# A change to a kernel

A Trainium2 kernel in raw Bass. Each change is traced through the code before it is run; then its result is given, and at the end why.

## The inputs

From the reference program:

~~~python
D_MODEL = 1024
BATCH = 1
SEQ = 512
DEPTH = 2
GRID_W = 64
CTX_LEN = 256
BRANCH = 256
MIX_WIDTH = 4 * BRANCH
CONV_K = 3
ATT_HEADS = 4
ATT_KV_HEADS = 2
HEAD_DIM = 64
ROPE_THETA = 10000.0
Q_BLOCK = 128
HG_HEADS = 4
HG_DK = BRANCH // HG_HEADS
HG_DV = BRANCH // HG_HEADS
HG_CHUNK = 64
FN_GROUPS = 4
FN_DIM = BRANCH // FN_GROUPS
EPS = 1e-6
IN_SPLITS = (256, 256, 256, 256,
             256, 128, 128, 256,
             256, 256, 256, 256, 256,
             256, 256)
IN_COLS = 3584
DEPTH_2 = 1
MEM_LEN = 256
ATTN_HEADS = 8
ATTN_KV_HEADS = 2
ATTN_HEAD_DIM = 64
ATTN_GROUP = ATTN_HEADS // ATTN_KV_HEADS
WINDOW = 128
ATTN_BLOCK = 128
DN_HEADS = 4
DN_HEAD_K = 128
DN_HEAD_V = 128
DN_CONV = 5
DN_CHUNK = 64
N_DIRS = 2
CROSS_HEADS = 4
CROSS_HEAD_DIM = D_MODEL // CROSS_HEADS
D_FF = -(-8 * D_MODEL // (3 * 256)) * 256
ATTN_WIDTH = ATTN_HEADS * ATTN_HEAD_DIM
DN_WIDTH = DN_HEADS * DN_HEAD_V
MIX_WIDTH_2 = ATTN_WIDTH + DN_WIDTH
_drawn_inputs = setup_inputs
def setup_inputs(seed=0):
    out = dict(first_inputs(seed))
    for name, value in second_inputs(seed + 1).items():
        if name != "x":
            out[name + "_2"] = value
    return out
def setup_inputs(seed=0):
    import zlib
    import numpy as np
    out = dict(_drawn_inputs(seed))
    spreads = {}
    factors = {'ctx': 6.41,
     'q_norm_g': 8.0,
     'k_norm_g': 8.0,
     'hgrn_lb': 4.22,
     'hgrn_norm_g': 2.711,
     'g_dn_out_2': 4.08,
     'attn_sink_2': 41.129,
     'g_mix_post_2': 3.407,
     'g_cross_pre_2': 4.478,
     'g_mem_2': 2.889,
     'g_cross_post_2': 12.92,
     'g_ffn_pre_2': 10.842,
     'g_ffn_post_2': 22.671}
    for name, (base, spread) in spreads.items():
        noise = np.random.default_rng([zlib.crc32(name.encode()), seed]).standard_normal(out[name].shape)
        drawn = base * np.exp(spread * noise) if base else spread * noise
        out[name] = __import__('jax').numpy.asarray(drawn.astype(out[name].dtype))
    for name, factor in factors.items():
        out[name] = (out[name] * factor).astype(out[name].dtype)
    return out
~~~

## The kernel

This version passes the check below. Parts that the changes do not touch are left out, as marked.

~~~python
from contextlib import ExitStack
import numpy as np
import concourse.bass as bass
from concourse import mybir
F32 = mybir.dt.float32
F32R = mybir.dt.float32r
I32 = mybir.dt.int32
ALU = mybir.AluOpType
ACT = mybir.ActivationFunctionType
AX = mybir.AxisListType
P = 128
D = 1024
KT = D // P
LAT, CTX = 512, 256
TOK = LAT + CTX
# ... lines 16 to 18 left out
DEPTH = 2
HD = 64
RING = 5
CHUNK = KT * P
LEVELS = 7
NEG = -1e30
HQ, HZ, FF, FB, HI, AQ, AK, AV, AZ, FU, FZ, CB, CZ, CC, CV = 0, 2, 4, 6, 8, 10, 12, 13, 14, 16, 18, 20, 22, 24, 26
NPROJ = 28
# ... lines 27 to 36 stand in the diff
        plan[name] = at
        at += n
    plan["end"] = at
    return plan
PLAN = chunk_plan()
# ... lines 42 to 49 stand in the diff
              ("out_2", KT, KT), ("cq", KT, KT), ("co", KT, KT), ("gu", 44, KT), ("down", 3 * KT, 22)]
    chunks, chunk_at, tile_at, c, t = {}, {}, {}, 0, 0
# ... lines 52 to 56 left out
def table(entries):
    at, out = 0, {}
    for name, n in entries:
        out[name] = (at, at + n)
# ... lines 61 to 67 stand in the diff
                         ("q_g", DEPTH), ("k_g", DEPTH), ("lb", 8), ("hg_g", DEPTH * 2), ("final_g", KT),
                         ("g_mix_pre", KT), ("conv2", 60), ("a_log", 8), ("dt_bias", 8), ("g_dn", 1), ("sink", 8),
                         ("g_mix_post", KT), ("g_cross_pre", KT), ("g_mem", KT), ("g_cross_post", KT),
                         ("g_ffn_pre", KT), ("g_ffn_post", KT)])
SPLIT_STREAM = [where(name, n) for name in SPLIT_CHUNKS for n in range(SPLIT_CHUNKS[name])]
def evacuation_plan():
    at, plan = 0, {}
# ... lines 75 to 85 left out
def build(nc, tokens, mem, positions, weights, const_d, const2_d, par_d, out):
    with ExitStack() as ctx:
        def sb(name, shape, dt=F32):
            return ctx.enter_context(nc.sbuf_tensor(name, shape, dt))
        def sem(name):
            return ctx.enter_context(nc.semaphore(name))
# ... lines 92 to 101 left out
        with ExitStack() as same_place:
            bufs = {n: same_place.enter_context(nc.sbuf_tensor(n, shape, F32)) for n, shape in shapes.items()}
        rounded_bufs = {n: sb(n + "_r", shape, F32R) for n, shape in shapes.items()}
        xn, proj, ring, const, work, scratch, state, qe_2, conv_tmp = bufs.values()
        def as_r(ap):
            return bass.AP(tensor=rounded_bufs[ap.tensor.name], offset=ap.offset, ap=ap.ap)
# ... lines 108 to 121 stand in the diff
        f_last = small[:, 160:166]
        row_max, neg_max, row_sum, row_inv = (small[:, 168 + 8 * n:176 + 8 * n] for n in range(4))
# ... lines 124 to 129 stand in the diff
        lf_b, a_b, e_b, m_b, ke_b, kt_b = (work[:, n] for n in range(6))
        v_tok = work[:, 6:8].rearrange("p j t -> p (j t)").rearrange("p (j c f) -> p j c f", j=2, c=NCH)
        k_tok = kt_b.rearrange("p (c f) -> p c f", c=NCH)
        def decay(u, l):
            if u % 2 == 0:
                return xn_t[:, l, :]
# ... lines 136 to 142 stand in the diff
        evacuated = sem("evacuated")
# ... lines 144 to 151 stand in the diff
        root_ready = sem("root_ready")
        scaled = sem("scaled")
# ... lines 154 to 164 left out
        qk_sq, qk_ms, qk_rt, qk_norm, qk_rot, qk_ready = (
            sem(n) for n in ("qk_sq", "qk_ms", "qk_rt", "qk_norm", "qk_rot", "qk_ready"))
# ... lines 167 to 196 left out
        probs = lambda m: xn[:, TOK * (m % 3):TOK * (m % 3) + TOK]
        probs_t = lambda m: xn[:, TOK * (3 + m % 2):TOK * (4 + m % 2)]
        ft_buf = scratch[:, 0:1024].rearrange("p (t f) -> p t f", t=NLAT)
# ... lines 200 to 208 stand in the diff
        def mix_lead(k):
            return (xn_t[:, 5, :], xn_t[:, 6, :], state_flat, xn_t[:, 0, :], xn_t[:, 7, :], work[:, 5, :],
                    conv_tmp[:, :], qe_2[:, :])[k]
        X_SPLITS = {"proj0": 0, "out0": KT, "proj1": KT + 1, "out1": 2 * KT + 1, "proj_2": 2 * KT + 2,
# ... lines 213 to 284 left out
            sem(n) for n in ("c_s", "c_max", "c_exp", "c_p", "c_pt_ps", "c_pt", "c_o_ps", "c_out"))
        ffn_ready = sem("ffn_ready")
# ... lines 287 to 302 stand in the diff
                    sp.wait_ge(chunk_used, turn * RING + (lead - RING + s + 1))
                    sp.dma_start(ring[:, s, :], weights[turn * RING + (lead + s)]).then_inc(landed[s], 16)
            for c in range(lead + turns * RING, PLAN["end"]):
                sp.wait_ge(chunk_used, c - RING + 1)
                sp.dma_start(ring[:, c % RING, :], weights[c]).then_inc(landed[c % RING], 16)
            sp.wait_ge(final_ready, KT)
            sp.dma_start(out, h[:, :, 0:LAT]).then_inc(stored, 16)
            sp.wait_ge(stored, 16)
        @block.gpsimd
        def _(pool):
            def link(ins):
                pool_count[0] += 1
                ins.then_inc(pool_chain, 1)
                pool.wait_ge(pool_chain, pool_count[0])
# ... lines 317 to 322 stand in the diff
                pool.tensor_copy(as_r(lead), src).then_inc(lead_ready, 1)
                pool.wait_ge(lead_ready, lead_count[0])
                pool.tensor_tensor(as_r(src), src, as_r(lead).bitcast(F32), ALU.subtract).then_inc(done, 1)
            def split_weights(stage, chunks=None):
                for n in chunks or range(SPLIT_CHUNKS[stage]):
                    c, m = where(stage, n), SPLIT_AT[stage] + n
                    pool.wait_ge(w_lead_ready, m + 1)
                    wt = ring[:, c % RING, :]
                    pool.tensor_tensor(as_r(wt), wt, as_r(w_lead[:, m % 2, :]).bitcast(F32), ALU.subtract).then_inc(w_split, 1)
# ... lines 332 to 340 left out
            def conv(ly):
                w = width(ly, CB)
                taps = prm["conv_w"].rearrange("p (l t j) -> p l t j", l=DEPTH, t=3)
                for j in range(2):
                    cb, cc, cv, cz, tmp = proj[:, CB + j, 0:w], proj[:, CC + j, 0:w], proj[:, CV + j, 0:w], proj[:, CZ + j, 0:w], conv_tmp[:, 0:w]
                    pool.wait_ge(evacuated, EVAC[f"proj{ly}"] + NPROJ)
# ... lines 347 to 370 left out
            def diagonal(ly, j):
                w = width(ly, HQ)
                u = ly * 4 + 2 * j + 1
                pool.wait_ge(lev_ready, LEVELS * (u + 1))
# ... lines 375 to 388 left out
            for s in range(NLAT):
                for l in range(LEVELS):
                    for d in range(2):
# ... lines 392 to 394 left out
                        elif l == 1:
                            pool.wait_ge(dn_t, 2 * (LEVELS * s) + d + 1)
# ... lines 397 to 419 left out
        def _(act):
# ... lines 421 to 430 left out
            def other(func):
                logs_loaded[0] = False
                return func
# ... lines 434 to 437 left out
            def square(n, k, src, w):
                if 8 * n + k >= 2:
                    act.wait_ge(sq_used, 8 * n + k - 1)
                act.activation(squares(n)[:, k % 2, 0:w], src, ACT.Square).then_inc(sq_ready, 1)
            def mean_root(n, w):
                logs_and_exps()
                act.wait_ge(sq_used, 8 * (n + 1))
                if n:
                    act.wait_ge(scaled, 8 * n)
                inverse_root(root[:, 0:w], pair_ps[:, 0:w], 1.0 / D, root_ready)
            def norm_root(n, src, w, source_ready):
                for k in range(KT):
# ... lines 450 to 461 stand in the diff
                act.activation(dst, wide_ps[:, g % 2, 0:w], func).then_inc(evacuated, 1)
                act.wait_ge(evacuated, g + 1)
            def weight_leads(stage, n, count=1):
                for i in range(n, n + count):
                    c, m = where(stage, i), SPLIT_AT[stage] + i
                    act.wait_ge(landed[c % RING], 16 * (c // RING + 1))
                    if m >= 2:
                        act.wait_ge(chunk_used, SPLIT_STREAM[m - 2] + 1)
                    act.activation(as_r(w_lead[:, m % 2, :]), ring[:, c % RING, :], ACT.Copy).then_inc(w_lead_ready, 1)
            def leads_after(stage, tile, following=None):
                n = SPLIT_CHUNKS[stage]
                step = 3 if stage == "down" else 1
                for i in range(step * tile + 2, step * tile + 2 + step):
                    if i < n:
                        weight_leads(stage, i)
# ... lines 477 to 483 stand in the diff
                        act.activation(xn_t[:, k, a:b], xn_t[:, k, a:b], ACT.Identity, bias=mod[:, ly, k, s:s + 1],
                                       scale=mod_scale[:, ly, k, s:s + 1]).then_inc(xn_ready, 1)
            def lower_bounds():
# ... lines 487 to 490 left out
                act.activation(lb_log, lb_log, ACT.Ln, bias=1.0).then_inc(lb_ready, 1)
            def softplus(u, j, d):
# ... lines 493 to 498 left out
                act.activation(e_b, e_b, ACT.Ln, bias=1.0).then_inc(hg_soft, 1)
            def hgrn_unit_start(ly, u, j, d):
                z = proj[:, (FF, FB)[d] + j, :]
                act.wait_ge(hg_lf, u + 1)
                bias = 0.0 if ly == 0 else lb_log1m[:, 2 * d + j:2 * d + j + 1]
                act.activation(z, m_b, ACT.Exp, bias=bias, scale=-1.0).then_inc(hg_k, 1)
                if ly == 1:
# ... lines 506 to 508 left out
                    act.activation(e_b, e_b, ACT.Ln, bias=1.0).then_inc(hg_abs, 1)
# ... lines 510 to 516 left out
            def level_decay(ly, u, l):
                w = TOK if ly == 0 else LAT
                act.wait_ge(lev_diff, 2 * (LEVELS * u + l + 1))
                act.activation(decay(u, l)[:, 0:w], decay(u, l)[:, 0:w], ACT.Exp).then_inc(lev_exp, 1)
            def keys_by_token(u):
                act.wait_ge(hg_kt_ps, u + 1)
                act.activation(kt_b, wide_ps[:, 0, 0:TOK], ACT.Copy).then_inc(hg_kt, 1)
# ... lines 524 to 533 left out
            def query_key_norm(ly, tile):
# ... lines 535 to 541 left out
                if step == 2:
                    act.wait_ge(qk_ms, m + 1)
                    if m:
                        act.wait_ge(qk_norm, m)
                    inverse_root(qk_root[:, 0:w], pair_ps[:, 0:w], 1.0 / HD, qk_rt)
            def attention(ly):
                act.wait_ge(vt_ps, 3 * ly + 3)
                act.activation(v_tok[:, 0], pair_ps[:, 0:TOK].rearrange("p (c f) -> p c f", c=NCH), ACT.Copy).then_inc(vt_ready, 1)
# ... lines 550 to 562 left out
            def probs_transposed(m, keys):
# ... lines 564 to 567 left out
                act.activation(probs_t(m)[:, a:b], pair_ps[:, a:b], ACT.Copy).then_inc(at_pt, 1)
            def fourier_step(ly, n):
                s, j, tt = ft_steps(ly)[n]
                m = FT0[ly] + n
                act.wait_ge(ft_a_ps, m + 1)
                if tt == 0 and (ly or s or j):
# ... lines 574 to 579 stand in the diff
                            if k == 0:
                                act.wait_ge(mem_landed, 16)
                            square(N_MEM, k, mem_x[:, k, :], CTX)
                    if ly and n == 4:
                        mean_root(N_MEM, CTX)
                    leads_after(f"out{ly}", n, "proj1" if ly == 0 else None)
                    g = EVAC[f"out{ly}"] + n
                    act.wait_ge(chunk_used, PLAN[f"out{ly}"] + n + 1)
# ... lines 588 to 601 left out
                    square_of_stream(ly, k, w)
                mean_root((N_LAYER1, N_FINAL)[ly], w)
# ... lines 604 to 629 stand in the diff
                    query_key_norm(ly, t)
                for j in range(2):
                    act.wait_ge(vt_ps, 3 * ly + j + 1)
                    act.activation(v_tok[:, j], duo_ps[:, 0:TOK].rearrange("p (c f) -> p c f", c=NCH), ACT.Copy).then_inc(vt_ready, 1)
# ... lines 634 to 664 left out
            act.wait_ge(chunk_used, PLAN["out1"] + KT)
            act.dma_start(const2, const2_d).then_inc(const2_landed, 16)
            act.wait_ge(hg_out, 4)
            act.wait_ge(chunk_used, PLAN["out1"] + KT)
            act.dma_start(pos_i, positions).then_inc(pos_landed, 16)
            def norm_leads(n, tiles=range(KT)):
                for k in tiles:
                    act.wait_ge(scaled, 8 * n + k + 1)
                    act.activation(as_r(lead_tile(k)[:, 0:LAT]), y_2[:, k, :], ACT.Copy).then_inc(norm_lead, 1)
# ... lines 674 to 679 left out
            for n in range(KT):
                g = EVAC["cv"] + n
                act.wait_ge(chunk_used, PLAN["cv"] + n + 1)
                act.activation(val_c[:, :, n * P:(n + 1) * P], wide_ps[:, g % 2, 0:2 * P].rearrange("p (t n) -> p t n", t=2),
                               ACT.Copy).then_inc(evacuated, 1)
# ... lines 685 to 732 left out
            for m in range(len(WIN) + 2):
# ... lines 734 to 743 left out
                act.activation(sink_e[:, one], prm["sink"][:, i + 4 * r:i + 4 * r + 1], ACT.Exp,
                               bias=neg_max2[:, one]).then_inc(w_exp, 1)
            for s in range(NLAT):
# ... lines 747 to 754 left out
                for l in range(1, LEVELS):
                    for d in range(2):
                        at = 2 * (6 * s + l - 1) + d
                        act.wait_ge(dn_y_ps, at + 1)
                        act.activation(dn(d, Y), dn_bank(d, 3), ACT.Copy).then_inc(dn_y, 1)
                for d in range(2):
                    act.wait_ge(dn_w_ps, 2 * s + d + 1)
                    act.activation(dn(d, WT), dn_bank(d, 0), ACT.Copy, scale=-1.0).then_inc(dn_w, 1)
                for d in range(2):
                    act.wait_ge(dn_v_ps, 2 * s + d + 1)
                    act.activation(dn(d, VN), dn_bank(d, 1), ACT.Copy).then_inc(dn_v, 1)
# ... lines 766 to 791 left out
            for m in range(len(CROSS) + 2):
                if m >= 2:
# ... lines 794 to 796 left out
                    act.activation(probs_t(m - 2)[:, 0:CTX], twin(m - 2)[:, 0:CTX], ACT.Copy).then_inc(c_pt, 1)
# ... lines 798 to 817 left out
        def _(dve):
            dve_count = [0]
            def link(ins):
                dve_count[0] += 1
# ... lines 822 to 835 stand in the diff
                dve.tensor_copy(as_r(lead), src).then_inc(x_lead, 1)
# ... lines 837 to 843 stand in the diff
                link(dve.tensor_scalar(lb_log1m, lb_log1m, -1.0, None, ALU.mult))
                link(dve.scalar_tensor_tensor(out=lb_log, in0=lb_e, scalar=0.0, in1=lb_log, op0=ALU.min, op1=ALU.subtract))
# ... lines 846 to 848 left out
            def hgrn_part(ly, u, j, d, part):
# ... lines 850 to 853 left out
                if part == 0:
                    dve.wait_ge(hg_soft, u + 1)
                    link(dve.scalar_tensor_tensor(out=lf_b, in0=z, scalar=0.0, in1=e_b, op0=ALU.min, op1=ALU.subtract))
                    dve.scalar_tensor_tensor(out=m_b, in0=z, scalar=0.0, in1=e_b, op0=ALU.max, op1=ALU.add).then_inc(hg_lf, 1)
                    if ly == 1:
                        dve.wait_ge(hg_lf, u + 1)
                        dve.tensor_scalar(lf_b, lf_b, lb_log1m[:, one:one + 1], None, ALU.add).then_inc(hg_lb, 1)
                if part == 1 and ly == 1:
                    dve.wait_ge(hg_abs, u - 3)
                    dve.scalar_tensor_tensor(out=lf_b, in0=lf_b, scalar=lb_log[:, one:one + 1], in1=e_b, op0=ALU.max,
                                             op1=ALU.add).then_inc(hg_lb, 1)
                    dve.wait_ge(hg_lb, 2 * (u - 4) + 2)
                if part in (1, 2):
                    if u:
                        dve.wait_ge(lev_diff, 2 * LEVELS * u)
# ... lines 869 to 873 left out
                        ins = dve.tensor_tensor_scan(dst, cst["ones"], src, 0.0, ALU.mult, ALU.add)
# ... lines 875 to 892 left out
                if 5 <= part < 5 + LEVELS:
# ... lines 894 to 896 left out
                    dve.wait_ge(lev_exp, LEVELS * u + l + 1)
# ... lines 898 to 945 left out
            def queries_keys(ly):
                for n, (t, w) in enumerate(qk_tiles(ly)):
# ... lines 948 to 950 left out
                    dve.scalar_tensor_tensor(out=x, in0=x, scalar=gain, in1=qk_root[:, 0:w], op0=ALU.mult,
                                             op1=ALU.mult).then_inc(qk_norm, 1)
                    dve.wait_ge(qk_rot, 3 * ly + n + 1)
                    link(dve.tensor_tensor(qk_turned[:, 0:LAT], duo_ps[:, 0:LAT], cst["sin"], ALU.mult))
                    link(dve.tensor_tensor(x[:, 0:LAT], x[:, 0:LAT], cst["cos"], ALU.mult))
                    dve.tensor_tensor(x[:, 0:LAT], x[:, 0:LAT], qk_turned[:, 0:LAT], ALU.add).then_inc(qk_ready, 1)
            def attention(ly):
                units = att_units(ly)
                for n in range(len(units) + 4):
# ... lines 960 to 973 left out
                    if n >= 4:
# ... lines 975 to 979 left out
                        dve.tensor_tensor(az, duo_ps[rows, 512 * (m % 2):512 * (m % 2) + CH], az, ALU.mult).then_inc(at_out, 1)
# ... lines 981 to 992 left out
            def residual(ly):
                w = width(ly, HQ)
                for n in range(KT):
                    dve.wait_ge(evacuated, EVAC[f"out{ly}"] + n + 1)
                    dve.tensor_tensor(h[:, n, 0:w], h[:, n, 0:w], resid[:, n % 2, 0:w], ALU.add).then_inc(h_ready, 1)
# ... lines 998 to 1001 left out
            for ly in range(DEPTH):
# ... lines 1003 to 1008 left out
                        split(xn_t[:, k - 2, :], lead_tile(k - 2))
# ... lines 1010 to 1015 stand in the diff
                        fourier(ly)
                    hgrn_part(ly, *units[0], part)
# ... lines 1018 to 1048 left out
            def scale_and_split(n, gain):
                for k in range(KT + 2):
# ... lines 1051 to 1053 left out
                    if k >= 2:
                        y, lead = y_2[:, k - 2, :], as_r(lead_tile(k - 2)[:, 0:LAT]).bitcast(F32)
                        dve.wait_ge(norm_lead, NORM_LEADS[n] + k - 1)
                        dve.tensor_tensor(as_r(y), y, lead, ALU.subtract).then_inc(x_split, 1)
# ... lines 1058 to 1066 left out
            def rope(n):
# ... lines 1068 to 1071 left out
                dve.tensor_tensor(x, x, t, ALU.add).then_inc(rp_ready, 1)
# ... lines 1073 to 1160 left out
            for s in range(NLAT):
# ... lines 1162 to 1165 left out
                for l in range(LEVELS):
                    for d in range(2):
                        at = 2 * (LEVELS * s + l) + d
# ... lines 1169 to 1214 left out
            for m in range(len(CROSS) + 4):
# ... lines 1216 to 1226 left out
                if m >= 4:
# ... lines 1228 to 1230 left out
                    dve.tensor_copy(o_c[:, 2 * hd:2 * hd + 2, c * CH:(c + 1) * CH],
                                    duo_ps[:, 512 * (n % 2):512 * (n % 2) + 256].rearrange("p (e t) -> p e t", e=2)).then_inc(c_out, 1)
# ... lines 1233 to 1242 left out
        def _(pe):
            def use_chunk(c):
                pe.wait_ge(landed[c % RING], 16 * (c // RING + 1))
                return ring[:, c % RING, :]
            def project(stage, tile, chunk, k_tiles, rhs, w, rhs_ready=None):
# ... lines 1248 to 1250 left out
                for k in range(k_tiles):
                    if k % KT == 0:
                        wt = use_chunk(chunk + k // KT)
# ... lines 1254 to 1258 left out
                    if k % KT == KT - 1 or k == k_tiles - 1:
                        last.then_inc(chunk_used, 1)
            def project_split(stage, tile, k_order, lead, rest, w, input_ready=None):
# ... lines 1262 to 1264 left out
                for n, k in enumerate(k_order):
                    if n % KT == 0:
                        at = tile * -(-len(k_order) // KT) + n // KT
# ... lines 1268 to 1278 left out
                    if n % KT == KT - 1 or n == len(k_order) - 1:
                        last.then_inc(chunk_used, 1)
            def after(before):
                return lambda n: pe.wait_ge(x_split, before + n + 1)
# ... lines 1283 to 1305 stand in the diff
                    last = pe.matmul(pair_ps[:, a:b], cst["ones"], squares(n)[:, k % 2, a:b], start=k == 0, stop=k == KT - 1)
                last.then_inc(sq_used, 1)
            def norm_sum(n, w):
                for k in range(KT):
                    norm_step(n, k, w)
# ... lines 1311 to 1326 left out
            def hgrn_unit(ly, u, j, d, following):
                if d == 0:
                    if j:
                        pe.wait_ge(hg_o, 2 * ly + j)
                    for a, b in pieces(width(ly, HQ)):
                        pe.matmul(pair_ps[:, a:b], zero[0:1, :], cst["cos"][0:1, 0:b - a], start=True, stop=False,
                                  skip_group_check=True)
                pe.wait_ge(lev_ready, LEVELS * (u + 1))
# ... lines 1335 to 1349 left out
                def values(n):
# ... lines 1351 to 1358 left out
                    for l in range(LEVELS):
                        last = pe.matmul(halves(o, 1 << l)[:, :, side, :], v_tok[:, j, c, rows],
                                         masked[:, m % 4, 64 * l:64 * l + 64], start=False, stop=l == LEVELS - 1,
                                         skip_group_check=True)
                    last.then_inc(sc_used, 1)
                    if n == len(tiles) - 1:
                        pe.matmul(pair_ps[:, c * CH:c * CH + 64], zero[0:1, :], cst["cos"][0:1, 0:64], start=False, stop=True,
                                  skip_group_check=True).then_inc(hg_o_ps, 1)
# ... lines 1367 to 1448 left out
            def fourier(ly):
                chunk = PLAN[f"dft{ly}"]
                m = FT0[ly]
                for s in (0, 1)[:2 - ly]:
# ... lines 1453 to 1455 left out
                    for j in range(2):
# ... lines 1457 to 1464 left out
                        for tt in range(n_t):
                            at = chunk + (tt if s == 0 else 0)
                            wt = use_chunk(at)
                            base = 0 if s == 0 else tt * 2 * size
                            for part in range(2):
                                last = pe.matmul(ft_bank(s, j)[:, 0:size], ft_buf[:, tt, part * P:(part + 1) * P],
                                                 wt[:, base + part * size:base + (part + 1) * size],
                                                 start=tt == 0 and part == 0, stop=tt == n_t - 1 and part == 1,
                                                 skip_group_check=True)
                            if j and (s == 0 or tt == n_t - 1):
                                last.then_inc(chunk_used, 1)
# ... lines 1476 to 1502 stand in the diff
                pe.wait_ge(vt_ready, 3 * ly + 2)
# ... lines 1504 to 1547 left out
            for n in range(KT):
                g = EVAC["cv"] + n
                pe.wait_ge(evacuated, g - 1)
                wt = use_chunk(PLAN["cv"] + n)
# ... lines 1552 to 1555 left out
                last.then_inc(chunk_used, 1)
# ... lines 1557 to 1575 left out
            wt = use_chunk(PLAN["ab_2"])
# ... lines 1577 to 1592 left out
                last = pe.transpose(duo_ps[:, c * CH:(c + 1) * CH], tile_2[:, AV2, c * CH:(c + 1) * CH], cst["ident"])
# ... lines 1594 to 1648 left out
                        pe.transpose(dn_bank(d, 0)[:, hd, :], tile_2[:, DK2 + hd, c * CH:(c + 1) * CH], cst["ident"])
                    for hd in range(4):
                        last = pe.transpose(dn_bank(d, 1)[:, hd, :], tile_2[:, DV2 + hd, c * CH:(c + 1) * CH], cst["ident"])
# ... lines 1652 to 1748 left out
def chunks_of(w):
    k, n = w.shape
    return w.reshape(k // P, P, n // P, P).transpose(2, 1, 0, 3).reshape(n // P, P, k)
def head_pairs(heads, width=HD):
    return np.concatenate([np.arange(h * width, (h + 1) * width) for h in heads])
def in_order():
    start = dict(zip(("cb", "cc", "cv", "cz", "aq", "ak", "av", "az", "hq", "ff", "fb", "hi", "hz", "fu", "fz"),
                     np.cumsum([0, 256, 256, 256, 256, 256, 128, 128, 256, 256, 256, 256, 256, 256, 256])))
    whole = lambda name, n=256: start[name] + np.arange(n)
    heads = head_pairs((0, 2, 1, 3))
# ... lines 1759 to 1764 stand in the diff
def dft_chunks():
    c, s = dft(LAT)
    lat = np.concatenate([c.reshape(NLAT, P, LAT), -s.reshape(NLAT, P, LAT)], axis=2)
# ... lines 1768 to 1774 left out
def level_masks(back):
    t = np.arange(P)
    return np.concatenate([half_mask(1 << l, back)[:, ((t >> l) & 1) == (0 if back else 1)] for l in range(LEVELS)], 1)
# ... lines 1778 to 1783 left out
def constants():
# ... lines 1785 to 1787 left out
    ang = np.concatenate([rows[:, None].astype(np.float32) * freqs, cols[:, None].astype(np.float32) * freqs], 1)
    wide = lambda f: np.tile(np.repeat(f(ang.astype(np.float64)), 2, axis=1), (1, 2)).T
    head = np.kron(np.eye(2), np.ones((HD, HD)))
    c, s = dft(HD)
# ... lines 1792 to 1798 stand in the diff
    c2 = np.concatenate([(s <= t), (s >= t)] + [half_mask(1 << l, back) for back in (False, True) for l in range(LEVELS)]
                        + [np.where(t >= s, 0, NEG), np.zeros((P, P)), np.where(t <= s, 0, NEG), rotation(halves),
# ... lines 1801 to 1803 left out
def in_2_order():
    return np.concatenate([head_pairs([h for i in range(4) for h in (i, i + 4)]), np.arange(512, 2816)])
def lay_out(i):
    a = {k: np.asarray(v) for k, v in i.items()}
    lat, ctx = dft_chunks()
# ... lines 1809 to 1820 stand in the diff
    w_in_2 = a["w_in_2"][0]
# ... lines 1822 to 1833 left out
    par = {
# ... lines 1835 to 1845 left out
    const, const2 = constants()
# ... lines 1847 to 1864 left out
~~~

## The check

Each version is built for the chip and then run in the instruction-level simulator with its race detector on. The run must end, and the outputs must be finite and agree with the reference within bounds. A version can fail by a data race, a semaphore race, a deadlock, NaN or inf, wrong values, a read of memory that it has not written, or a refusal by the build. The simulator fills memory that was never written with NaN and refuses most reads of bytes that still belong to an earlier tile. The race detector takes semaphore waits and drains, with what follows from them, as order. Queue order serves between TensorE's matmuls and transposes, except in the row-tile case below; on another engine it does not order a compute instruction's write after an earlier compute instruction's read, whatever the distance. It also counts as data races, when nothing orders them, two engines on one PSUM bank and 32-partition quadrant, reads included; two matmuls from different row tiles of one tiling mode into one bank and quadrant; and two Pool instructions in which different Q7 cores both read or both write the same 16 partitions, the cores being counted from each operand's start partition. A wait on an engine's compute instruction covers its earlier compute instructions. Most reads of SBUF or PSUM bytes last written under another tensor's name are refused, padding included.

## Change 1, to the kernel above

~~~diff
--- before.py
+++ after.py
@@ -27,10 +27,12 @@
 MIX = [CB, CB + 1, AZ, AZ + 1, HZ, HZ + 1, FZ, FZ + 1]
 CTX_TILES_LAST = (FF, FF + 1, FB, FB + 1, HI, HI + 1, AK, AV)
 N_MOD = 3 * KT
+MOD_FIRST = 2 * KT
+N_GATE = N_MOD - MOD_FIRST
 FOURIER_CHUNKS = {0: NLAT + 1, 1: NLAT}
 def chunk_plan():
     at, plan = 0, {}
-    for name, n in ([("mod0", N_MOD), ("proj0", NPROJ + N_MOD), ("dft0", FOURIER_CHUNKS[0]), ("out0", KT),
+    for name, n in ([("mod0", MOD_FIRST), ("proj0", NPROJ + N_MOD + N_GATE), ("dft0", FOURIER_CHUNKS[0]), ("out0", KT),
                      ("proj1", NPROJ), ("dft1", FOURIER_CHUNKS[1]), ("out1", KT)]
                     + [("ck", KT), ("cv", KT), ("proj_2", 22), ("ab_2", 1), ("out_2", KT), ("cq", KT), ("co", KT),
                        ("gu", 44), ("down", 3 * KT)]):
@@ -42,8 +44,10 @@
 def where(stage, n):
     if stage == "mod1":
         return PLAN["proj0"] + 2 * n
+    if stage == "gate0":
+        return PLAN["proj0"] + 2 * N_MOD + 3 * (n // 2) + n % 2
     if stage == "proj0":
-        return PLAN["proj0"] + n + min(n + 1, N_MOD)
+        return PLAN["proj0"] + (2 * n + 1 if n < N_MOD else 2 * N_MOD + 3 * (n - N_MOD) + 2)
     return PLAN[stage] + n
 def split_plan():
     stages = [("proj0", NPROJ, KT), ("out0", KT, KT), ("proj1", NPROJ, KT), ("out1", KT, KT), ("proj_2", 22, KT),
@@ -61,7 +65,7 @@
         at += n
     return out, at
 CONST_COLS, N_CONST = table([("ident", P), ("ones", P), ("ones_head", P), ("rot_pair", P), ("cos", LAT), ("sin", LAT),
-                             ("dft_ch", 2 * P), ("level0", LEVELS * 64), ("level1", LEVELS * 64)])
+                             ("dft_ch", 2 * P), ("level0", LEVELS * 64), ("level1", LEVELS * 64), ("pick", 2)])
 CONST2_COLS, N_CONST2 = table([("tri0", P), ("tri1", P), ("inv0", LEVELS * P), ("inv1", LEVELS * P),
                                ("window", 3 * P), ("rot_half", P), ("inv_freq", 1)])
 PAR_COLS, N_PAR = table([("c", 2 * KT), ("norm_g", DEPTH * KT), ("b_mod", DEPTH * N_MOD), ("conv_w", DEPTH * 6),
@@ -108,14 +112,13 @@
         par = sb("par_sb", [P, N_PAR])
         zero = sb("zero", [P, P])
         eps = sb("eps", [P, 1])
-        small = sb("small", [P, 520 + P])
+        small = sb("small", [P, 520])
         wide_ps = ctx.enter_context(nc.psum_tensor("wide_ps", [P, 2, 1024], F32))
         pair_ps = ctx.enter_context(nc.psum_tensor("pair_ps", [P, 1024], F32))
         duo_ps = ctx.enter_context(nc.psum_tensor("duo_ps", [P, 1024], F32))
         xn_t = xn[:, :].rearrange("p (k t) -> p k t", k=KT)
         cst = {n: const[:, a:b] for n, (a, b) in CONST_COLS.items()}
         prm = {n: par[:, a:b] for n, (a, b) in PAR_COLS.items()}
-        c_act = small[:, 0:16]
         mod = small[:, 16:112].rearrange("p (l n s) -> p l n s", l=DEPTH, n=N_MOD)
         mod_scale = small[:, 112:144].rearrange("p (l n s) -> p l n s", l=DEPTH, n=KT)
         lb_e, lb_log, lb_log1m, lb_neg = (small[:, 144 + 4 * n:148 + 4 * n] for n in range(4))
@@ -124,6 +127,7 @@
         masked = scratch[:, 0:4 * LEVELS * 64].rearrange("p (n t) -> p n t", n=4)
         w_lead = scratch[:, :].rearrange("p (n t) -> p n t", n=2)
         state_flat = state[:, :, :, :].rearrange("p d c f -> p (d c f)")
+        c_wide = state_flat[:, LAT:TOK].rearrange("p (k s) -> p k s", s=32)
         sq = work[:, 0:2]
         root = work[:, 2]
         resid = work[:, 3:5]
@@ -136,7 +140,7 @@
             return proj[:, CZ + l, :] if l < LEVELS - 1 else conv_tmp[:, :]
         def q_decayed(u):
             return qe_2[:, :] if u % 2 else xn_t[:, LEVELS, :]
-        setup_landed = sem("setup_landed")
+        par_landed, const_landed = sem("par_landed"), sem("const_landed")
         tokens_landed = [sem(f"tokens_landed{n}") for n in range(KT // 2)]
         landed = [sem(f"chunk_landed{n}") for n in range(RING)]
         chunk_used = sem("chunk_used")
@@ -144,8 +148,7 @@
         dve_chain, act_chain, pool_chain = sem("dve_chain"), sem("act_chain"), sem("pool_chain")
         ready = sem("fixed_ready")
         c_ready = sem("c_ready")
-        mod_row_sum, mod_row, mod_row_used, mod_turned = (
-            sem(n) for n in ("mod_row_sum", "mod_row", "mod_row_used", "mod_turned"))
+        mod_row, mod_turned = sem("mod_row"), sem("mod_turned")
         mod_ready = sem("mod_ready")
         lb_ready = sem("lb_ready")
         sq_ready, sq_used = sem("sq_ready"), sem("sq_used")
@@ -200,9 +203,18 @@
         def ft_steps(ly):
             return [(s, j, tt) for s in (0, 1)[:2 - ly] for j in range(2) for tt in range((NLAT, 2)[s])]
         FT0 = {0: 0, 1: 12}
-        mod_ps = [duo_ps[:, 512 * ly:512 * ly + 2 * N_MOD] for ly in range(DEPTH)]
-        mod_row_ps = lambda ly, n: wide_ps[0:2, n % 2, 0:P] if ly == 0 else duo_ps[0:2, 512 + P:512 + 2 * P]
-        mod_row_sb = lambda ly, n: work[0:2, 3 + n % 2, 0:P] if ly == 0 else small[0:2, 520:520 + P]
+        mod_ps = [duo_ps[:, 512 + 2 * N_MOD * ly:512 + 2 * N_MOD * (ly + 1)] for ly in range(DEPTH)]
+        mod_row_ps = lambda ly, b: wide_ps[:, b % 2, 0:2 * P] if ly == 0 and b < KT else duo_ps[:, 768:1024]
+        def mod_row_sb(n):
+            if n < KT:
+                return work[:, 3 + n % 2, 0:2 * P]
+            at = 2 * P * (n % 2)
+            return proj[:, CV + 1, at:at + 2 * P] if n < KT + N_MOD // 2 else qe_2[:, at:at + 2 * P]
+        def mod_chunk(ly, m):
+            if ly == 0:
+                return where("mod0", m) if m < MOD_FIRST else where("gate0", m - MOD_FIRST)
+            return where("mod1", m)
+        MOD_BLOCKS = [(0, b) for b in range(KT)] + [(1, b) for b in range(N_MOD // 2)] + [(0, b) for b in range(KT, N_MOD // 2)]
         ft_bank = lambda s, j: wide_ps[:, j, :] if s else duo_ps[:, 512 * j:512 * j + 512]
         def lead_tile(k):
             return conv_tmp[:, :] if k == 2 else work[:, k, :]
@@ -287,16 +299,17 @@
         block = ctx.enter_context(nc.Block())
         @block.sync
         def _(sp):
-            sp.dma_start(par[:, :], par_d).then_inc(setup_landed, 16)
-            sp.dma_start(const[:, :], const_d).then_inc(setup_landed, 16)
-            lead = -(-(N_MOD + 1) // RING) * RING
+            sp.dma_start(par[:, :], par_d).then_inc(par_landed, 16)
+            lead = 4 * RING
             for c in range(lead):
                 if c >= RING:
                     sp.wait_ge(chunk_used, c - RING + 1)
                 sp.dma_start(ring[:, c % RING, :], weights[c]).then_inc(landed[c % RING], 16)
-                if c < KT // 2:
-                    part = slice(2 * c, 2 * c + 2)
-                    sp.dma_start(h[:, part, :], tokens[:, part, :]).then_inc(tokens_landed[c], 16)
+                if c == 0:
+                    sp.dma_start(const[:, :], const_d).then_inc(const_landed, 16)
+                if 1 <= c <= KT // 2:
+                    part = slice(2 * c - 2, 2 * c)
+                    sp.dma_start(h[:, part, :], tokens[:, part, :]).then_inc(tokens_landed[c - 1], 16)
             turns = (PLAN["end"] - lead) // RING
             with sp.Fori(0, turns) as turn:
                 for s in range(RING):
@@ -317,6 +330,7 @@
             pool_count = [0]
             pool.memset(zero[:, :], 0.0).then_inc(ready, 1)
             pool.memset(eps[:, :], EPS).then_inc(ready, 1)
+            pool.memset(c_wide[:, :, :], 0.0).then_inc(ready, 1)
             lead_count = [0]
             def split(src, lead, done):
                 lead_count[0] += 1
@@ -450,12 +464,14 @@
                     source_ready(k)
                     square(n, k, src(k), w)
                 mean_root(n, w)
-            def modulation_row(ly, n):
-                m = N_MOD * ly + n
-                act.wait_ge(mod_row_sum, m + 1)
-                if m >= 2:
-                    act.wait_ge(mod_row_used, m - 1)
-                act.activation(mod_row_sb(ly, n), mod_row_ps(ly, n), ACT.Copy).then_inc(mod_row, 1)
+            def modulation_row(n):
+                ly, b = MOD_BLOCKS[n]
+                act.wait_ge(chunk_used, mod_chunk(ly, 2 * b + 1) + 1)
+                if n >= 2:
+                    act.wait_ge(mod_turned, n - 1)
+                if n == KT + N_MOD // 2:
+                    act.wait_ge(qk_norm, 3)
+                act.activation(mod_row_sb(n), mod_row_ps(ly, b), ACT.Copy).then_inc(mod_row, 1)
             def evacuate(stage, tile, chunks, w, dst, func=ACT.Copy):
                 g = EVAC[stage] + tile
                 act.wait_ge(chunk_used, chunks)
@@ -477,7 +493,7 @@
                     elif following:
                         weight_leads(following, i - n)
             def modulate(ly):
-                act.wait_ge(mod_ready, 2 * (ly + 1))
+                act.wait_ge(mod_ready, (2, 4)[ly])
                 for k in range(KT):
                     act.wait_ge(scaled, 8 * ly + k + 1)
                     for s, (a, b) in enumerate(pieces(TOK)):
@@ -574,6 +590,7 @@
                     act.wait_ge(ft_y_ps, 4 * ly + 2 * s + j)
                 act.activation(ft_buf[:, tt, :], pair_ps[:, 512 * (m % 2):512 * (m % 2) + 256], ACT.Copy).then_inc(ft_a, 1)
             def output(ly):
+                act.wait_ge(mod_ready, 5)
                 for n in range(KT):
                     if ly and n < 4:
                         for k in (2 * n, 2 * n + 1):
@@ -604,26 +621,25 @@
             def square_of_stream(ly, k, w):
                 act.wait_ge(h_ready, KT * ly + k + 1)
                 square((N_LAYER1, N_FINAL)[ly], k, h[:, k, 0:w], w)
-            act.wait_ge(setup_landed, 32)
-            act.wait_ge(ready, 2)
-            act.activation(c_act, prm["c"], other(ACT.Silu)).then_inc(c_ready, 1)
+            act.wait_ge(par_landed, 16)
+            act.wait_ge(ready, 3)
+            act.activation(c_wide[:, :, 0:2], prm["c"].rearrange("p (k s) -> p k s", s=2), other(ACT.Silu)).then_inc(c_ready, 1)
             lower_bounds()
             for ly in range(DEPTH):
                 w = TOK
                 if ly == 0:
-                    for n in range(N_MOD):
-                        k = n - 4
-                        if 0 <= k < KT:
-                            act.wait_ge(tokens_landed[k // 2], 16)
-                            square(0, k, h[:, k, :], TOK)
-                        if k == KT:
-                            mean_root(0, TOK)
-                        modulation_row(0, n)
+                    for k in range(KT):
+                        modulation_row(k)
+                        act.wait_ge(tokens_landed[k // 2], 16)
+                        square(0, k, h[:, k, :], TOK)
+                    mean_root(0, TOK)
                     weight_leads("proj0", 0, 2)
                 modulate(ly)
                 for t in range(NPROJ):
-                    if ly == 0 and t < N_MOD:
-                        modulation_row(1, t)
+                    if ly == 0 and t < N_MOD and t % 2:
+                        modulation_row(KT + t // 2)
+                    if ly == 0 and t >= N_MOD:
+                        modulation_row(KT + N_MOD // 2 + t - N_MOD)
                     leads_after(f"proj{ly}", t)
                     evacuate(f"proj{ly}", t, where(f"proj{ly}", t) + 1, width(ly, t), proj[:, t, 0:width(ly, t)],
                              other(ACT.Silu) if t in SILU_TILES else ACT.Copy)
@@ -822,14 +838,20 @@
                 ins.then_inc(dve_chain, 1)
                 dve.wait_ge(dve_chain, dve_count[0])
             def modulation(ly):
-                dve.wait_ge(mod_turned, ly + 1)
-                bias = prm["b_mod"][:, ly * N_MOD:(ly + 1) * N_MOD].unsqueeze(2).broadcast_to([P, N_MOD, 2])
-                dve.tensor_tensor(mod[:, ly], mod_ps[ly].rearrange("p (n s) -> p n s", s=2), bias,
+                n = (MOD_FIRST, N_MOD)[ly]
+                dve.wait_ge(mod_turned, (KT, len(MOD_BLOCKS))[ly])
+                bias = prm["b_mod"][:, ly * N_MOD:ly * N_MOD + n].unsqueeze(2).broadcast_to([P, n, 2])
+                dve.tensor_tensor(mod[:, ly, 0:n], mod_ps[ly][:, 0:2 * n].rearrange("p (n s) -> p n s", s=2), bias,
                                   ALU.add).then_inc(mod_ready, 1)
                 dve.wait_ge(mod_ready, 2 * ly + 1)
                 gain = prm["norm_g"][:, ly * KT:(ly + 1) * KT].unsqueeze(2).broadcast_to([P, KT, 2])
                 dve.scalar_tensor_tensor(out=mod_scale[:, ly], in0=mod[:, ly, KT:2 * KT], scalar=1.0, in1=gain, op0=ALU.add,
                                          op1=ALU.mult).then_inc(mod_ready, 1)
+            def first_gates():
+                dve.wait_ge(mod_turned, len(MOD_BLOCKS))
+                bias = prm["b_mod"][:, MOD_FIRST:N_MOD].unsqueeze(2).broadcast_to([P, N_GATE, 2])
+                dve.tensor_tensor(mod[:, 0, MOD_FIRST:], mod_ps[0][:, 2 * MOD_FIRST:].rearrange("p (n s) -> p n s", s=2), bias,
+                                  ALU.add).then_inc(mod_ready, 1)
             x_count = [0]
             def split(src, lead):
                 x_count[0] += 1
@@ -837,7 +859,7 @@
                 dve.wait_ge(x_lead, x_count[0])
                 dve.tensor_tensor(as_r(src), src, as_r(lead).bitcast(F32), ALU.subtract).then_inc(x_split, 1)
             def lower_bounds():
-                dve.wait_ge(setup_landed, 32)
+                dve.wait_ge(par_landed, 16)
                 dve.tensor_tensor(lb_e, prm["lb"][:, 4:8], prm["lb"][:, 0:4], ALU.subtract).then_inc(lb_ready, 1)
                 dve.wait_ge(lb_ready, 2)
                 link(dve.scalar_tensor_tensor(out=lb_log1m, in0=lb_e, scalar=0.0, in1=lb_log, op0=ALU.max, op1=ALU.add))
@@ -1010,6 +1032,7 @@
                 queries_keys(ly)
                 if ly == 0:
                     modulation(1)
+                    first_gates()
                 units = hg_units(ly)
                 for part in range(PARTS):
                     if part == PARTS - 1:
@@ -1283,23 +1306,21 @@
             def mix_ready(ly):
                 return lambda n: (pe.wait_ge(mix_split, 7 * ly + n + 1) if n < KT - 1 else
                                   pe.wait_ge(x_split, X_SPLITS[f"out{ly}"] + 1))
-            def modulation_tile(ly, n):
-                if n:
-                    modulation_turn(ly, n - 1)
-                wt = use_chunk(where(f"mod{ly}", n))
-                for k in range(KT):
-                    last = pe.matmul(mod_row_ps(ly, n), c_act[:, 2 * k:2 * k + 2], wt[:, k * P:(k + 1) * P],
-                                     start=k == 0, stop=k == KT - 1, skip_group_check=True)
+            def modulation_part(ly, m):
+                b, half = divmod(m, 2)
+                wt = use_chunk(mod_chunk(ly, m)).rearrange("p (k n) -> p k n", k=4)
+                for k in range(4):
+                    last = pe.matmul(mod_row_ps(ly, b)[32 * k:32 * k + 32, :], c_wide[:, 4 * half + k, :], wt[:, k, :],
+                                     start=half == 0, stop=half == 1, skip_group_check=True)
                 last.then_inc(chunk_used, 1)
-                pe.matmul(mod_row_ps(ly, n)[:, 0:64], zero[0:1, 0:2], cst["cos"][0:1, 0:64], start=False, stop=True,
-                          skip_group_check=True).then_inc(mod_row_sum, 1)
-            def modulation_turn(ly, n):
-                pe.wait_ge(mod_row, N_MOD * ly + n + 1)
-                pe.matmul(mod_ps[ly][:, 2 * n:2 * n + 2], mod_row_sb(ly, n), cst["ident"][0:2, 0:2], start=True, stop=True,
-                          skip_group_check=True).then_inc(mod_row_used, 1)
-                if n == N_MOD - 1:
-                    pe.matmul(mod_ps[ly][:, 2 * n:2 * n + 2], zero[0:1, :], cst["cos"][0:1, 0:2], start=False, stop=True,
-                              skip_group_check=True).then_inc(mod_turned, 1)
+            def modulation_turn(n):
+                ly, b = MOD_BLOCKS[n]
+                pe.wait_ge(mod_row, n + 1)
+                for t in range(2):
+                    at = 2 * (2 * b + t)
+                    last = pe.matmul(mod_ps[ly][:, at:at + 2], mod_row_sb(n)[:, t * P:(t + 1) * P], cst["pick"], start=True,
+                                     stop=True, skip_group_check=True)
+                last.then_inc(mod_turned, 1)
             def norm_step(n, k, w):
                 pe.wait_ge(sq_ready, 8 * n + k + 1)
                 for a, b in pieces(w):
@@ -1476,27 +1497,44 @@
                         pe.matmul(ft_bank(s, j)[:, 0:64], zero[0:1, :], cst["cos"][0:1, 0:64], start=False, stop=True,
                                   skip_group_check=True).then_inc(ft_y_ps, 1)
                     chunk += chunks
-            pe.wait_ge(setup_landed, 32)
-            pe.wait_ge(ready, 2)
+            pe.wait_ge(ready, 3)
             pe.wait_ge(c_ready, 1)
-            for n in range(N_MOD):
-                modulation_tile(0, n)
-                if 5 <= n < 5 + KT:
-                    norm_step(0, n - 5, TOK)
-            modulation_turn(0, N_MOD - 1)
+            for b in range(KT):
+                if b >= 2:
+                    pe.wait_ge(mod_row, b - 1)
+                modulation_part(0, 2 * b)
+                if b == 0:
+                    pe.wait_ge(const_landed, 16)
+                if b:
+                    modulation_turn(b - 1)
+                modulation_part(0, 2 * b + 1)
+                if b >= 2:
+                    norm_step(0, b - 2, TOK)
+            modulation_turn(KT - 1)
+            norm_step(0, KT - 2, TOK)
+            norm_step(0, KT - 1, TOK)
             for ly in range(DEPTH):
                 for t in range(NPROJ):
+                    if ly == 0 and t % 2 == 0 and 0 < t <= N_MOD:
+                        modulation_turn(KT + t // 2 - 1)
+                    if ly == 0 and t > N_MOD:
+                        modulation_turn(KT + N_MOD // 2 + t - N_MOD - 1)
+                    if ly == 0 and t == 0:
+                        pe.wait_ge(mod_ready, 1)
                     if ly == 0 and t < N_MOD:
-                        modulation_tile(1, t)
-                    if ly == 0 and t == N_MOD:
-                        modulation_turn(1, N_MOD - 1)
+                        modulation_part(1, t)
+                    if ly == 0 and t >= N_MOD:
+                        modulation_part(0, MOD_FIRST + 2 * (t - N_MOD))
+                        modulation_part(0, MOD_FIRST + 2 * (t - N_MOD) + 1)
                     query_key_sums(ly, t)
                     project_split(f"proj{ly}", t, range(KT), lead_tile, lambda k: xn_t[:, k, :], width(ly, t),
                                   after(X_SPLITS[f"proj{ly}"]) if t == 0 else None)
+                if ly == 0:
+                    modulation_turn(len(MOD_BLOCKS) - 1)
                 for j in range(2):
                     pe.wait_ge(evacuated, EVAC[f"proj{ly}"] + NPROJ)
                     pe.wait_ge(qk_ready, 3 * ly + 3)
-                    pe.wait_ge(mod_ready, 4)
+                    pe.wait_ge(mod_ready, 5)
                     if j:
                         pe.wait_ge(vt_ready, 3 * ly + 1)
                     by_token(proj[:, HI + j, :], duo_ps, vt_ps)
@@ -1759,6 +1797,8 @@
     return np.concatenate([whole("hq"), whole("hz"), whole("ff"), whole("fb"), whole("hi"), start["aq"] + heads,
                            whole("ak", 128), whole("av", 128), start["az"] + heads, whole("fu"), whole("fz"),
                            whole("cb"), whole("cz"), whole("cc"), whole("cv")])
+def mod_chunks(w):
+    return w.reshape(2, 4, P, N_MOD // 2, 2 * P).transpose(3, 0, 2, 1, 4).reshape(N_MOD, P, CHUNK)
 def dft(n):
     k = np.outer(np.arange(n), np.arange(n)) % n
     return np.cos(2 * np.pi * k / n) / np.sqrt(n), np.sin(2 * np.pi * k / n) / np.sqrt(n)
@@ -1792,7 +1832,7 @@
     ch = np.concatenate([np.kron(np.eye(2), c), np.kron(np.eye(2), s)], 1)
     pairs = [(64 * h + 2 * i, 64 * h + 2 * i + 1) for h in range(2) for i in range(32)]
     c1 = np.concatenate([np.eye(P), np.ones((P, P)), head, rotation(pairs), wide(np.cos), wide(np.sin), ch,
-                         level_masks(False), level_masks(True)], 1)
+                         level_masks(False), level_masks(True), np.kron(np.ones((4, 1)), np.eye(32, 2))], 1)
     s, t = np.arange(P)[:, None], np.arange(P)[None, :]
     halves = [(64 * h + i, 64 * h + 32 + i) for h in range(2) for i in range(32)]
     inv_freq = (10000.0 ** (-np.arange(32, dtype=np.float32) / 32)).astype(np.float32)
@@ -1809,12 +1849,15 @@
     heads = head_pairs((0, 2, 1, 3))
     out_rows = np.concatenate([np.arange(256), 256 + heads, np.arange(512, 1024)])
     dn_rows = np.concatenate([head_pairs([h for k in range(4) for h in (k, k + 4)]), np.arange(512, 1024)])
-    stream = [chunks_of(a["w_mod"][0])]
+    mods = [mod_chunks(a["w_mod"][ly]) for ly in range(DEPTH)]
+    stream = [mods[0][0:MOD_FIRST]]
     for ly in range(DEPTH):
         proj = chunks_of(a["w_in"][ly][:, in_order()])
         if ly == 0:
-            pairs = np.stack([chunks_of(a["w_mod"][1]), proj[0:N_MOD]], 1).reshape(2 * N_MOD, P, CHUNK)
-            proj = np.concatenate([pairs, proj[N_MOD:]], 0)
+            pairs = np.stack([mods[1], proj[0:N_MOD]], 1).reshape(2 * N_MOD, P, CHUNK)
+            gates = mods[0][MOD_FIRST:].reshape(N_GATE // 2, 2, P, CHUNK)
+            threes = np.concatenate([gates, proj[N_MOD:, None]], 1).reshape(-1, P, CHUNK)
+            proj = np.concatenate([pairs, threes], 0)
         stream += [proj, lat.astype(np.float32)]
         stream += [ctx.astype(np.float32)] if ly == 0 else []
         stream += [chunks_of(a["w_out"][ly][out_rows])]
~~~

### Trace

1. Hunks in order.
- Plan: mod0 shrinks to 16 chunks; proj0 holds 28+24+8 = 60; `where` gains "gate0".
- Const table: gains "pick" (2 columns). `small` loses 128 columns and `c_act` becomes `c_wide` in `state_flat[:, 512:768]`.
- Semaphores: `setup_landed` splits in two; `mod_row_sum` and `mod_row_used` go.
- Rows: PSUM rows use `wide_ps` or `duo_ps[:, 768:1024]`; SBUF rows use work 3/4, proj tile 27 or `qe_2`; `mod_ps` is at `duo_ps` 512..608.
- SP: lead 20, new order of the const and token loads. Pool: third memset.
- ACT: `modulation_row`, `modulate`, `output` and loops. DVE: partial `modulation`, `first_gates`.
- PE: `modulation_part`, `modulation_turn`, loops.
- Host: `mod_chunks`, `pick`, stream order.

2. Chunk totals. Before: 24+52 = 76; now 16+60 = 76. The offsets are 2m for mod1, 2n+1 for proj n<24, then 48+3i, 49+3i and 50+3i for gate, gate, proj. The last is 59. PE uses part, then project, for t<24, and two parts, then project, for t≥24, so `chunk_used` counts in stream order. The host puts pairs, then threes. It agrees.

3. SP. Lead 20 is a multiple of 5, so slot s matches c%5. The loop waits for `turn*RING + (lead-RING+s+1)` = c-4, as the ring needs. Tokens: c = 1..4 load h tiles 2c-2..2c-1 and signal `tokens_landed[c-1]`, 0..3. Complete.

4. Arithmetic. `w.reshape(2, 4, P, 12, 256).transpose(3,0,2,1,4)` gives chunk 2b+half, with row p and piece k equal to w[(4*half+k)*128+p, 256b..]. The matmul pairs it with `c_wide[:, 4 * half + k, :]`, the same input tile. Output partition 32k+s holds the partial sum of sample s; s≥2 is zero. `pick` = ones(4,1)⊗eye(32,2) is [128,2] and adds the four quadrants. The turn writes column 2*(2b+t), tile 2b+t. Blocks 0..7 give tiles 0..15 (shift, scale), and 8..11 give the gates 16..23. Correct.

5. Does a `start` wipe a partial sum? Each half-0 matmul writes 32 partitions, one quadrant; the Trainium skill's PSUM page says the clear covers the bank in the quadrants written. So the four do not disturb one another. In the first phase half 0 and half 1 are separated by `modulation_turn(b - 1)`, which writes the second `duo_ps` bank, while the row is in `wide_ps`: safe. In layer 1 row and turn share that `duo_ps` bank. Turns run at even t, before `modulation_part(1, t)` with half 0; t odd has no turn while t<24. Trips: t=2 turn(8), half 0 of block 1; t=3 half 1; t=4 turn(9). At t=24 turn(19), then both gate halves; t=27 turn(22), halves; turn(23) after the loop. No clear falls inside a group. Bits only are cleared, so finished `mod_ps` columns stay.

6. Bank collisions. ACT reads the row after `chunk_used` of half 1. PE next touches that `duo_ps` bank in the turn, behind `mod_row` n+1. For `wide_ps`, b≥2 waits `mod_row` b-1, so block b-2 is copied; banks alternate. DVE reads layer 0's `mod_ps` after `mod_turned` 8; PE's next write to the bank is behind `mod_ready` 1. At the end DVE reads after `mod_turned` 24, and PE's transposes wait for `mod_ready` 5. The rotated q/k uses `duo_ps[:, 0:LAT]`, another bank. Before project tile 0, turn(7) has waited for all eight copies out of `wide_ps`.

7. Row buffers. `modulation_row` n≥2 waits `mod_turned` n-1, so block n-2 of that slot is turned. Proj tile 27 serves blocks 8..19, last read by turn(19) at t=24; evacuation of tile 27 waits for its `chunk_used`, later on PE. Work 3/4 are overwritten by lead tiles only after `modulate`, behind `mod_ready` 2. `qe_2` serves 20..23, after `qk_norm` 3. DVE waits for `mod_turned` 24 before its scan work. The placement of the q/k buffers and the tile steps of `query_key_norm` are in lines left out; the wait for `qk_norm` 3 at t=24 comes eleven tiles after tile 12 is evacuated.

8. `c_wide`. Pool zeroes all 256 columns, ACT waits `ready` 3 and writes `[:, :, 0:2]`, PE waits `ready` 3 and `c_ready`. All bytes are written under the name `state`. The last read is the gate part at t=27. Could state work overwrite it sooner? The DVE scan work follows `mod_turned` 24; work gated on tile 27's evacuation is also after that part. The unseen q/k scratch might use `state`; the printed slices do not show it, and the region starts at LAT.

9. Deadlock in the first phase. ACT k=3: row(3) needs chunk 7 used, which PE does at b=3 after turn(2), needing row(2). Then square(3) waits `sq_used` 2, norm_step(1) at b=3, needing square(1). PE b=4 needs `mod_row` 3, then 4, both done. At the end: turn(7), norm steps 6 and 7, `mean_root` at 8. It closes.

10. Deadlock with three chunks per tile in a ring of five. At ACT tile t≥23, `leads_after` waits for proj tile t+2. For t=24 it is offset 56, which needs offset 51 used: the first gate chunk of tile 25. PE reaches it after project(24), which needs tile 24's lead and split (made earlier) and evacuation of tile 22, then turn(20), which needs row 20, copied by ACT at the start of t=24 before `leads_after`. No wait on evacuate(24) lies in between. t=23: offset 53 needs 48, behind turn(19), whose row is copied at the start of t=23. t=25: offset 59 needs 54, behind turn(21), likewise. Had the row copy come after the lead, this would cycle; it does not.

11. Semaphores. `mod_ready` goes 1,2 (layer 0), 3,4 (layer 1), 5 (gates), all in order on DVE. `modulate` waits 2 or 4, `output` waits 5. Layer 0 modulate needs tiles 0..15 only.

12. Removed setup waits. PE waits `const_landed` before the first turn, which also precedes the `ones` matmuls; DVE's `cst` reads follow `mod_turned` 8, hence the same load. ACT and DVE wait `par_landed` before `prm`. Pool's reads follow evacuations, so they inherit both.

13. Legality. Output starts 0/32/64/96 with M=32 and K=128 are column tiles the skill's TensorE page allows, and all lie in one row tile. N=256 fp32 is half a bank. Whether the builder takes partition 96 is not printed. SBUF shrinks by 512 B in `small` and grows by 8 B in `const`.

14. The riskiest access is the shared `duo_ps` bank for rows and turns; the even-t turn ahead of half 0 and its `mod_row` wait close it. The ring in step 10 also closes. What remains is unseen q/k scratch and the builder's view of start 96. The forecast is a pass.

Verdict before the run: it passes the check (chance of passing: 80 in 100).

### Result

The version passed the check. It also gave the right result on a Trainium2 chip.

## Why change 1 passed

A near version failed with a data race:

~~~text
PsumBankConflict: PSUM bank conflict (core 0): Activation READ(duo_ps) and the earlier DVE READ(duo_ps) both use PSUM bank 7, partitions 0-31, and nothing orders them: the earlier instruction is DVE instruction #44 and engine Activation is only synchronized with DVE instructions through #40.
Prior Instruction I-3838 : DVE TensorTensor wait:S[mod_turned]>=20 out=[dt.float32@small_set+64:[[520, 128], [1, 48]]] in=[dt.float32@duo_ps_set+560:[[1024, 128], [1, 48]], dt.float32@par_sb_set+56:[[257, 128], [1, 24], [0, 2]]] op=AluOpType.add  update:S[mod_ready]++1
[cut]
~~~

From that version to this one:

~~~diff
--- before.py
+++ after.py
@@ -840,5 +840,5 @@
             def modulation(ly):
                 n = (MOD_FIRST, N_MOD)[ly]
-                dve.wait_ge(mod_turned, (KT, KT + N_MOD // 2)[ly])
+                dve.wait_ge(mod_turned, (KT, len(MOD_BLOCKS))[ly])
                 bias = prm["b_mod"][:, ly * N_MOD:ly * N_MOD + n].unsqueeze(2).broadcast_to([P, n, 2])
                 dve.tensor_tensor(mod[:, ly, 0:n], mod_ps[ly][:, 0:2 * n].rearrange("p (n s) -> p n s", s=2), bias,
~~~

It passes. The easiest place to break is PSUM bank 7, the second half of `duo_ps`. It holds both `mod_ps` regions (columns 512 to 607) and the row area `duo_ps[:, 768:1024]`.

DVE reads layer 1's 48 columns from 560 in `modulation(1)`. ACT copies blocks 8 to 23 out of the same bank. The wait `(KT, len(MOD_BLOCKS))[ly]` is 24 for layer 1. Turn 23 waits for `mod_row` 24, so all 24 ACT copies and all turns are complete before DVE reads. Later PE use of the bank waits for `mod_ready` 5.

The near version waited for `KT + N_MOD // 2` = 20. Layer 1's values were complete then, but gate blocks 20 to 23 were still to come. The message shows `mod_turned>=20`, the read at `duo_ps_set+560`, and an unordered ACT read of bank 7. The ACT instruction is cut; it is likely one of those gate-row copies. Different columns do not help: the Trainium skill's PSUM page says two engines on one bank and quadrant collide, reads against reads included. That page and the message agree. The near version on a chip is not run.

Layer 0's read at count 8 is protected by PE's `pe.wait_ge(mod_ready, 1)` before the first layer 1 part.

The trace in hindsight. The forecast was right. Step 6 decided it: "DVE reads after `mod_turned` 24". It did not pair that read with ACT's gate-row copies, although its fact closes that pair; step 14 instead named rows against turns as the riskiest access. Steps 7 and 8 left the q/k scratch open because its lines are left out, and step 13 left open whether the builder takes output partition 96. The pass and the correct chip result settle the build doubt and show no harm from the scratch placement.

To carry over. When finished results and a later producer's staging area share a PSUM bank, check that the reader of the results waits for every other engine's accesses to that bank, not only for its own data to be complete, or that the accesses it does not wait for are held behind the read, as at layer 0's read.
